# A change to a kernel

A Trainium2 kernel in raw Bass. Each change is traced through the code before it is run; then its result is given, and at the end why.

## The inputs

From the reference program:

~~~python
D_MODEL = 1024
BATCH = 1
SEQ = 512
DEPTH = 2
GRID_W = 64
CTX_LEN = 256
N_MIXERS = 3
DN_ALPHA = (2 * DEPTH) ** 0.25
DN_BETA = (8 * DEPTH) ** -0.25
LN_EPS = 1e-5
RK_HEAD = 64
RK_HEADS = D_MODEL // RK_HEAD
RK_DECAY_LORA = 64
RK_ICLR_LORA = 64
RK_GATE_LORA = 128
RK_DECAY_SCALE = math.exp(-0.5)
RK_GN_EPS = 64e-5
POOL_WINDOWS = (2, 4, 8, 16)
POOL_GROUP = D_MODEL // len(POOL_WINDOWS)
GDN_HEAD = 128
GDN_HEADS = D_MODEL // GDN_HEAD
GDN_CONV = 4
GDN_CHUNK = 64
GDN_NORM_EPS = 1e-6
GDN_IN = 4 * D_MODEL + 4 * GDN_HEADS
D_FF = 2816
N_EXPERTS = 8
TOP_K = 2
D_FF_EXPERT = 1408
N_RWKV_LAYERS = len(range(0, DEPTH, N_MIXERS))
N_POOL_LAYERS = len(range(1, DEPTH, N_MIXERS))
N_GDN_LAYERS = len(range(2, DEPTH, N_MIXERS))
N_DENSE_LAYERS = len(range(0, DEPTH, 2))
N_MOE_LAYERS = len(range(1, DEPTH, 2))
DEPTH_2 = 1
HEAD_DIM = 64
MIX_WIDTH = D_MODEL
WIDTH_A = MIX_WIDTH // 2
WIDTH_B = MIX_WIDTH - WIDTH_A
N_HEADS_A = WIDTH_A // HEAD_DIM
CONV_WIDTH = 3
def setup_inputs(seed=0):
    out = dict(first_inputs(seed))
    for name, value in second_inputs(seed + 1).items():
        if name != "x":
            out[name + "_2"] = value
    return out
def setup_inputs(seed=0):
    import zlib
    import numpy as np
    out = dict(_drawn_inputs(seed))
    spreads = {}
    factors = {'ctx': 5.675,
     'c_ctx': 5.844,
     'rk_w1': 3.408,
     'rk_w2': 3.507,
     'rk_k_k': 6.218,
     'rk_lnx_g': 3.09,
     'rk_lnx_b': 8.0,
     'moe_router_b': 5.662,
     'norm1_g_2': 3.198,
     'q_norm_a_2': 8.0,
     'k_norm_a_2': 8.0,
     'q_norm_b_2': 8.0,
     'k_norm_b_2': 8.0,
     'lambda_q1_2': 3.799,
     'lambda_k1_2': 3.555,
     'lambda_q2_2': 4.277,
     'lambda_k2_2': 3.64,
     'conv_b_2': 5.056}
    for name, (base, spread) in spreads.items():
        noise = np.random.default_rng([zlib.crc32(name.encode()), seed]).standard_normal(out[name].shape)
        drawn = base * np.exp(spread * noise) if base else spread * noise
        out[name] = jnp.asarray(drawn.astype(out[name].dtype))
    for name, factor in factors.items():
        out[name] = (out[name] * factor).astype(out[name].dtype)
    return out
~~~

## The kernel

This version passes the check below. Parts that the changes do not touch are left out, as marked.

~~~python
from contextlib import ExitStack
import numpy as np
from concourse import mybir
from concourse.bass import AP, IndirectOffsetOnAxis, ds
F32 = mybir.dt.float32
I32 = mybir.dt.int32
F32R = mybir.dt.float32r
ALU = mybir.AluOpType
ACT = mybir.ActivationFunctionType
AX = mybir.AxisListType.X
P = 128
D = 1024
KT = D // P
SEQ = 512
CTX = 256
TOK = CTX + SEQ
# ... lines 17 to 34 left out
CH = 64
NCH = TOK // CH
# ... lines 37 to 42 left out
COLS = {}
# ... lines 44 to 50 left out
CONST = {}
# ... lines 52 to 58 left out
class Marks:
    def __init__(self, sem, names, first=0):
        self.sem, self.names, self.next, self.first = sem, list(names), 0, first
        assert len(set(self.names)) == len(self.names)
    def at(self, name, it=0):
        return it * len(self.names) + self.names.index(name) + (1 + self.first)
    def trips(self, it):
        return it * len(self.names) + self.first
    def begin(self, eng):
        eng.sem_inc(self.sem, self.first)
# ... lines 69 to 72 left out
class Ring:
    def __init__(self, nc, ctx):
        with nc.sbuf_tensor("w_ring_parts", [P, SLOTS * SLOT], F32R) as self.parts:
            pass
        self.all = ctx.enter_context(nc.sbuf_tensor("w_ring", [P, SLOTS * SLOT], F32))
# ... lines 78 to 95 left out
class Split:
    def __init__(self, nc, ctx, ring, name, width):
        self.nc, self.ring, self.width = nc, ring, width
        hi, lo = (ctx.enter_context(nc.sbuf_tensor(f"sb_{q}_{name}", [P, SLOTS, width], F32R)) for q in ("hi", "lo"))
        self.hi, self.lo = ([t[:, s, :] for s in range(SLOTS)] for t in (hi, lo))
# ... lines 101 to 104 left out
    def rest(self, dve, s, trip):
        dve.wait_ge(self.ring.rounded[s], self.ring.splits[s] + trip + 1)
        w = self.ring.buf[s][:, 0:self.width]
        self.nc.vector.tensor_tensor(self.lo[s], w, self.hi[s].bitcast(F32), ALU.subtract).then_inc(self.ring.split[s], 1)
    def project(self, pe, ps, n, m_tiles, k_tiles, hi, lo, entered):
        ring = self.ring
        def body(s, trip, c):
            pe.wait_ge(ring.split[s], ring.splits[s] + trip + 1)
            pe.wait_ge(ring.drained[s], ring.drained_at(s, trip - 1))
            for m in range(m_tiles):
                out = ps[:, 2 * s + m, :]
                for k in range(k_tiles):
                    at = (k * m_tiles + m) * P
                    w_hi = self.hi[s][:, at:at + P]
                    w_lo = self.lo[s][:, at:at + P]
                    if c == 0 and m == 0:
                        pe.wait_ge(entered[0], entered[1] + k + 1)
                    pe.matmul(out, w_hi, lo(k), start=(k == 0), stop=False)
# ... lines 123 to 131 left out
class Stream:
    EARLY, HALF = 9, FT // 2
    def __init__(self, kernel, ctx, name, up=FT):
        self.nc, self.ring, self.name, self.UP = kernel.nc, kernel.ring, name, up
        self.hi, self.lo = ([ctx.enter_context(self.nc.sbuf_tensor(f"sb_{q}_{name}{i}", [P, 2 * KT * P], F32R)) for i in range(2)]
                            for q in ("hi", "lo"))
# ... lines 138 to 146 left out
        n, at, width = self.where(item)
        before = item - 2
# ... lines 149 to 156 left out
    def rest(self, dve, item):
        n, at, width = self.where(item)
        dve.wait_ge(self.w_hi, item + 1)
        self.nc.vector.tensor_tensor(self.lo[item % 2][:, 0:width], self.ring.buf[n % SLOTS][:, at:at + width],
                                     self.hi[item % 2][:, 0:width].bitcast(F32), ALU.subtract).then_inc(self.w_lo, 1)
    def up(self, pe, ps, n, hi, lo, entered=None):
        ring, s, w_hi, w_lo = self.ring, n % SLOTS, self.hi[n % 2], self.lo[n % 2]
        pe.wait_ge(self.w_lo, n + 1)
        pe.wait_ge(ring.drained[s], ring.drained_at(s, n // SLOTS - 1))
        for m in range(2):
            out = ps[:, 2 * s + m, :]
            for k in range(KT):
# ... lines 169 to 171 left out
                pe.matmul(out, w_hi[:, at:at + P], lo(k), start=(k == 0), stop=False)
# ... lines 173 to 175 left out
    def down(self, pe, ps, c, hi, lo):
# ... lines 177 to 180 left out
        for b in range(2):
            item = self.UP + 2 * c + b
            w_hi, w_lo = self.hi[item % 2], self.lo[item % 2]
            pe.wait_ge(self.w_lo, item + 1)
            for i in range(self.HALF):
# ... lines 186 to 188 left out
                pe.matmul(out, w_hi[:, at:at + P], lo(k), start=(k == 0), stop=False)
# ... lines 190 to 196 left out
    def hidden_rest(self, dve, k, x, lo, hi):
        dve.wait_ge(self.x_hi, k + 1)
        self.nc.vector.tensor_tensor(lo, x, hi.bitcast(F32), ALU.subtract).then_inc(self.x_lo, 1)
class Entry:
    def __init__(self, kernel, ctx, name, src, own, gamma, beta, layer, scale, shift, SQ, R, H, HH=None, HL=None):
# ... lines 202 to 211 left out
        self.dve_m = kernel.marks(name + "_dve", (["s01", "s23", "s03"] + [f"c{k}" for k in range(KT)] if center else
                                                  ["q7", "q6", "s67", "q5", "s57"]) + ["by"] + ["scaled"] * center + ["plus", "rec"]
# ... lines 214 to 219 left out
    def tensor(self, pe, idle=None):
        ps, src, SQ, mean = self.k.ps, self.src, self.SQ, self.k.con("mean")
        if self.center:
            for x, part in enumerate((src[:, 6, :], src[:, 7, :], SQ[:, 2, :], SQ[:, 0, :])):
# ... lines 224 to 238 left out
        S, dve_m, act_m = self.nc.scalar, self.dve_m, self.act_m
# ... lines 240 to 249 left out
        S, dve_m, act_m = self.nc.scalar, self.dve_m, self.act_m
# ... lines 251 to 262 left out
    def vector_sums(self, dve, weights):
        V, SQ, R, src, own, dve_m, act_m, ps = (self.nc.vector, self.SQ, self.R, self.src, self.own, self.dve_m, self.act_m, self.k.ps)
# ... lines 265 to 287 left out
        V.reciprocal(R[:, :], R[:, :]).then_inc(*dve_m.did("rec"))
        dve.wait_ge(dve_m.sem, dve_m.at("rec"))
# ... lines 290 to 306 left out
class Norm:
    def __init__(self, kernel, src, gamma, beta, layer, scale, shift, SQ, R):
# ... lines 309 to 311 left out
        self.pe_m, self.act_m, self.dve_m, self.pool_m = (Marks(sem, names, at) for sem, names, at in zip(kernel.norm_sems, (
            ["mean", "var"], [f"q{k}" for k in tiles] + ["root"] + [f"x{k}" for k in tiles],
            ["s01", "s23", "s03"] + [f"c{k}" for k in tiles] + ["rec"] + [f"n{k}" for k in tiles] + [f"h{k}" for k in tiles],
# ... lines 315 to 319 left out
    def tensor(self, pe, idle):
        ps, src, SQ, mean = self.k.ps, self.src, self.SQ, self.k.con("mean")
        for x, part in enumerate((src[:, 6, :], src[:, 7, :], SQ[:, 2, :], SQ[:, 0, :])):
# ... lines 323 to 334 left out
        S, src, dve_m, act_m = self.nc.scalar, self.src, self.dve_m, self.act_m
# ... lines 336 to 345 left out
    def vector(self, dve, weights):
        V, src, SQ, R, ps, dve_m, act_m = self.nc.vector, self.src, self.SQ, self.R, self.k.ps, self.dve_m, self.act_m
# ... lines 348 to 356 left out
        V.reciprocal(R[:, :], R[:, :]).then_inc(*dve_m.did("rec"))
        dve.wait_ge(dve_m.sem, dve_m.at("rec"))
# ... lines 359 to 382 left out
def project(pe, ring, ps, n, m_tiles, k_tiles, moving, width=BANK, between=None):
# ... lines 384 to 393 left out
class Kernel:
# ... lines 395 to 398 left out
    def sb(self, ctx, name, *shape):
        return ctx.enter_context(self.nc.sbuf_tensor("sb_" + name, [P, *shape], F32))
    def right(self, ctx, name):
        return ctx.enter_context(self.nc.sbuf_tensor("sb_" + name, [P, KT, SEQ], F32, side="right"))
    def before(self, name, *shape):
        with self.nc.sbuf_tensor(f"sb_{name}", [P, *shape], F32) as early:
            pass
        return early
    def shared(self, ctx, name, *shape):
        with self.nc.sbuf_tensor(f"sb_{name}", [P, *shape], F32) as whole:
            pass
        return whole, ctx.enter_context(self.nc.sbuf_tensor(f"sb_{name}_rest", [P, *shape], F32R))
    def marks(self, name, names, first=0):
        return Marks(self.sem(name), names, first)
    def sem(self, name):
        sem = self.nc.alloc_semaphore(name=name)
# ... lines 415 to 439 left out
            self.ps = ctx.enter_context(nc.psum_tensor("ps", [P, 8, BANK], F32))
# ... lines 441 to 475 left out
    def opening(self, h, xx, xk, xv, xr, TW, TA, TG, s_wr, KV1, s_kst, XKL, XVL, XVH):
        nc, A, ring, ps, mod = self.nc, self.A, self.ring, self.ps, self.mod
        S, V, G = nc.scalar, nc.vector, nc.gpsimd
# ... lines 479 to 498 left out
        with ExitStack() as st:
# ... lines 500 to 504 left out
            first = [ring.buf[s][:, 0:2048] for s in range(3)]
            first += [xk[:, :, :].rearrange("p k n -> p (k n)")[:, i * 2048:(i + 1) * 2048] for i in range(3)]
            first += [xv[:, :, :].rearrange("p k n -> p (k n)")[:, i * 2048:(i + 1) * 2048] for i in range(2)]
# ... lines 508 to 513 left out
            with nc.Block() as block:
                @block.sync
                def _(sp):
                    sp.dma_start(self.par[:, :], A["params"]).then_inc(s_par, 16)
                    for c in range(NADA):
                        sp.dma_start(first[c], A["w_ada"][c]).then_inc(s_in[c], 16)
# ... lines 520 to 539 left out
                def _(pe):
                    pe.wait_ge(s_silu, 2)
                    for c in range(NADA):
                        pe.wait_ge(s_in[c], 16)
                        for kt in range(4):
                            last = pe.matmul(ps[0:2, c // 2, :], self.cs[:, 0, 4 * (c % 2) + kt, :],
                                             first[c][:, kt * BANK:(kt + 1) * BANK],
# ... lines 547 to 556 left out
                    def lora(i, k, src, spans):
                        for b, (c, d) in enumerate(spans):
# ... lines 559 to 574 left out
                    for i, (q, need, src) in enumerate((("w", "xw", xk), ("a", "xa", xv))):
# ... lines 576 to 686 left out
                def _(dve):
                    for i, eps in enumerate((LN_EPS, GN_EPS, RMS_EPS)):
# ... lines 689 to 746 left out
                    for c in range(KT):
# ... lines 748 to 760 left out
                        for turn, cb in enumerate(SCALE_AT.get(c, ())):
                            if turn == 1:
# ... lines 763 to 778 left out
    def pairs(self, TW, TA, TG, YG, xr, s_wr, s_kst):
        nc, A, ring, ps = self.nc, self.A, self.ring, self.ps
        V, S, G = nc.vector, nc.scalar, nc.gpsimd
        N, QUADS = KT, NCH // 4
# ... lines 783 to 790 stand in the diff
            if d == 0:
                return n * CH
# ... lines 793 to 802 stand in the diff
            return p, [4 * q + i for i in range(4)]
        def quad(g):
            p, cur = front(g) if g < NG else (None, [])
            pp, prev = front(g - 1) if g else (None, [])
# ... lines 807 to 812 left out
            out += [(p, f"first{n}") for n in cur]
# ... lines 814 to 820 left out
            for lev in range(LAST + 1):
                for head in "XT":
                    for n in cur:
                        out.append((p, f"{head}{lev}.{n}"))
                        if turns and (head == "X" or n % 4):
                            out.append(turns.pop(0))
                        if head == "T" and lev < LAST:
                            turns.append((p, f"turn{lev}.{n}"))
# ... lines 829 to 834 stand in the diff
                for n in range(turn, turn + 1 + (x in ("Pnorm", "Pg"))):
                    plan.append(("receptance", 0, n))
                turn = n + 1
            plan.append(("feature", 0, x))
        for p in range(N):
            rec = [x for q in range(QUADS) for x in quad(QUADS * p + q)]
            cut = main.index("Gin1") + 1
            ready = [("feature", p + 1, x) for x in main] if p + 1 < N else []
            ended = [("output", p - 1, x) for x in outs] if p else []
            mixed, rest = [], ready[cut:]
            for k, x in enumerate(ended):
                mixed.append(x)
                if x[2][0] in "APG" and rest and k < outs.index("Drec0"):
                    mixed += rest[:1]
                    rest = rest[1:]
            early, after = [("feature", p, x) for x in late] + ready[:cut], mixed + rest
            ends = [sum(len(quad(QUADS * p + j)) for j in range(q + 1)) for q in range(QUADS)]
            quiet = set()
# ... lines 853 to 869 stand in the diff
        plan += [("rec", *x) for x in quad(NG)] + [("output", N - 1, x) for x in outs]
        fronts = [x for kind, p, x in plan if kind == "rec" and p == 0 and x.rstrip("0123456789.") in FRONT]
        links = [x for kind, p, x in plan if kind == "rec" and p == 0 and x not in fronts]
        def following(names, table):
            return [y + x[len(x.rstrip("0123456789.")):] for x in names for y in table.get(x.rstrip("0123456789."), ())]
# ... lines 875 to 878 left out
        dve_f = self.marks("front_dve", following(fronts, {"score": ["LK"], "first": ["first"], "X": ["x"], "turn": ["turn"]}))
# ... lines 880 to 882 left out
        f_pe, f_act, f_dve, f_pool = (self.marks("feat_" + e, [x[1:] for x in feats if x[0] == c])
                                      for e, c in (("pe", "P"), ("act", "A"), ("dve", "D"), ("pool", "G")))
        o_pe, o_act, o_dve, o_pool = (self.marks("out_" + e, [x[1:] for x in outs if x[0] == c])
# ... lines 886 to 889 left out
        with ExitStack() as st:
# ... lines 891 to 907 left out
            VT = ring.all[:, 12 * 512:12 * 512 + 2 * TOK].rearrange("p (u c n) -> p u c n", u=2, c=NCH)
            heads = (slice(0, CH), slice(CH, P))
# ... lines 910 to 920 left out
            def turned(tokens, h):
                return ps[tokens, 4, :].rearrange("p (o h n) -> p o h n", o=4, h=2)[:, :, h, :]
            with nc.Block() as block:
                @block.sync
                def _(sp):
# ... lines 926 to 938 left out
                    for hh in heads:
# ... lines 940 to 947 left out
                    for p in range(2, N):
                        sp.wait_ge(f_pool.sem, f_pool.at("coefin", p - 2))
                        sp.wait_ge(f_pe.sem, f_pe.at("g", p - 2))
                        sp.wait_ge(f_dve.sem, f_dve.at("bonus", p - 2))
# ... lines 952 to 957 left out
                def _(pool):
                    def feature(x, p):
                        u = p % 2
                        k, r, ex, sg, Pi, v = k2[:, u, :], r2[:, u, :], EX[:, p % 3], SG[:, u], PI[:, u], V2[:, u, :]
                        def act(name):
                            pool.wait_ge(f_act.sem, f_act.at(name, p))
                        def own(name):
                            pool.wait_ge(f_pool.sem, f_pool.at(name, p))
                        if x == "kq":
                            pool.wait_ge(s_kw[u], 32 * (p // 2 + 1))
                            if p:
                                pool.wait_ge(f_dve.sem, f_dve.at("kkn", p - 1))
                            return G.tensor_scalar(kq[:, :], k, par(4, p), None, ALU.mult)
                        if x == "ex0":
                            pool.wait_ge(f_dve.sem, f_dve.at("scan0.2", p))
# ... lines 973 to 975 left out
                        if x == "ex1":
                            pool.wait_ge(f_dve.sem, f_dve.at("scan1.2", p))
# ... lines 978 to 983 left out
                        if x == "kka":
                            pool.wait_ge(f_dve.sem, f_dve.at("kkn", p))
# ... lines 986 to 1013 left out
                    def output(x, p):
                        u = p % 2
                        def act(name):
                            pool.wait_ge(o_act.sem, o_act.at(name, p))
                        if x == "y":
                            pool.wait_ge(act_c.sem, act_c.at(f"Y{NCH - 1}", p))
                            if p:
# ... lines 1021 to 1027 stand in the diff
                            pool.wait_ge(f_dve.sem, f_dve.at("bonus", p))
                            return G.tensor_tensor(YS[:, 1, :], YS[:, 1, :], BON[:, u], ALU.add)
                        pool.wait_ge(o_pool.sem, o_pool.at("bonus", p))
                        return G.tensor_tensor(YG[:, p, :], YS[:, 1, :], GT[:, u], ALU.mult)
# ... lines 1032 to 1056 left out
                def _(pe):
                    def feature(x, p):
                        u = p % 2
                        W = W2[:, u, :]
                        def act(name, q=p):
                            pe.wait_ge(f_act.sem, f_act.at(name, q))
                        def both(lhsT, src):
                            for b in range(2):
                                last = pe.matmul(ps[:, 6 + b, 0:H6], lhsT, src[:, b * H6:(b + 1) * H6], start=True, stop=True)
                            return last
# ... lines 1067 to 1073 stand in the diff
                            act("w0")
                            return both(W[:, P:2 * P], TW)
                        if x == "a0":
                            act("w1")
# ... lines 1078 to 1085 left out
                        if x == "g":
                            act("root")
                            if p >= 2:
                                pe.wait_ge(o_dve.sem, o_dve.at("yc", p - 2))
                            return pe.matmul(ps[:, 6, :], W[:, 4 * P:5 * P], TG[:, :], start=True, stop=True)
                        if x == "v":
# ... lines 1092 to 1094 left out
                                pe.wait_ge(o_act.sem, o_act.at("root", p - 2))
                            for c in range(NCH // 2):
                                last = pe.transpose(ps[:, 6 + c // 3, c % 3 * P:(c % 3 + 1) * P], V2[:, u, c * P:(c + 1) * P],
                                                    self.con("id"))
# ... lines 1099 to 1112 stand in the diff
                        pe.wait_ge(o_act.sem, o_act.at("sq", p))
                        if p + 1 < N:
                            pe.wait_ge(f_dve.sem, f_dve.at("bonus", p + 1))
                        return pe.matmul(ps[:, 7, :], self.con("hmean"), YS[:, 0, :], start=True, stop=True)
                    for kind, p, x in plan:
# ... lines 1118 to 1132 left out
                        if kind == "output":
                            if x[0] == "P":
                                output(x[1:], p).then_inc(*o_pe.did(x[1:]))
                                if p == N - 1 and x == "Pvar":
# ... lines 1137 to 1139 left out
                        if head in ("first", "turn"):
# ... lines 1141 to 1146 left out
                        def at(d):
                            return slice(chunk_at(n, d), chunk_at(n, d) + CH)
                        if head == "score":
# ... lines 1150 to 1160 left out
                            for d in range(2):
                                for o, w in ((0, FB), (2, FK)):
                                    for hh in heads:
# ... lines 1164 to 1170 left out
                        elif head == "trans":
# ... lines 1172 to 1179 left out
                            for d in range(2):
                                first = min(chunk_at(n, d), chunk_at(n + 1, d))
                                for o, w in enumerate((FK, FB)):
                                    to = (2 * d + o) * P
                                    last = pe.transpose(ps[:, 4, to:to + P], w[:, d, first:first + P], ident)
                        elif head == "X":
                            if lev:
                                pe.wait_ge(act_f.sem, act_f.at(f"t{lev - 1}.{n}", p))
                            else:
                                pe.wait_ge(dve_f.sem, dve_f.at(f"first{n}", p))
                            for d in range(2):
                                for hh in heads:
                                    last = pe.matmul(ps[hh, i, d * CH:(d + 1) * CH], M[hh, d, 0, :], tb[hh, d, 0, :],
                                                     start=True, stop=True)
                        elif head == "T":
                            pe.wait_ge(dve_f.sem, dve_f.at(f"x{lev}.{n}", p))
                            if lev:
                                pe.wait_ge(dve_f.sem, dve_f.at(f"turn{lev - 1}.{n}", p))
                            else:
                                pe.wait_ge(pool_f.sem, pool_f.at(f"firstT{n}", p))
                            for d in range(2):
                                to = 256 + d * CH
                                for hh in heads:
                                    w, src = (tb[hh, d, 1, :], x2[hh, d, :]) if lev < LAST else (x2[hh, d, :], tb[hh, d, 1, :])
                                    last = pe.matmul(ps[hh, i, to:to + CH], w, src, start=True, stop=True)
                        elif head == "W":
# ... lines 1206 to 1212 stand in the diff
                                    last = pe.matmul(ps[hh, 5, to:to + CH], M[hh, d, 2, :], VT[hh, u, chunk_at(n, d) // CH, :], start=True, stop=(n == 0))
                                if n:
                                    for hh in heads:
                                        last = pe.matmul(ps[hh, 5, to:to + CH], FA[hh, d, at(d)], Zb[hh, n % 2, d, :],
                                                         start=False, stop=True)
                        elif head == "U":
                            pe.wait_ge(act_c.sem, act_c.at(f"W{n}", p))
                            for d in range(2):
                                to = 2 * P + d * CH
                                for hh in heads:
                                    last = pe.matmul(ps[hh, 5, to:to + CH], tb[hh, d, 1, :], Ws[hh, d, :], start=True, stop=True)
                        elif head == "Z":
                            pe.wait_ge(act_c.sem, act_c.at(f"U{n}", p))
                            for d in range(2):
                                to = 3 * P + d * CH
                                for hh in heads:
                                    pe.matmul(ps[hh, 5, to:to + CH], tr[d][hh, 0, :], VT[hh, u, chunk_at(n, d) // CH, :], start=True, stop=False)
                                if n:
                                    for hh in heads:
                                        pe.matmul(ps[hh, 5, to:to + CH], ident[hh, hh], Zb[hh, n % 2, d, :], start=False, stop=False)
                                for hh in heads:
                                    last = pe.matmul(ps[hh, 5, to:to + CH], tr[d][hh, 1, :], Us[hh, d, :], start=False, stop=True)
                        elif head == "Y":
# ... lines 1236 to 1238 left out
                            for d in range(2):
                                to = d * CH
                                c = chunk_at(n, d) - CTX
                                for hh in heads:
                                    pe.matmul(ps[hh, 4, to:to + CH], Zb[hh, n % 2, d, :], FR[hh, d, c:c + CH], start=True, stop=False)
                                for hh in heads:
                                    pe.matmul(ps[hh, 4, to:to + CH], VT[hh, u, chunk_at(n, d) // CH, :], M[hh, d, 3, :], start=False, stop=False)
                                for hh in heads:
# ... lines 1247 to 1249 left out
                def _(act):
                    def feature(x, p):
# ... lines 1252 to 1278 left out
                        if x == "rk":
                            act.wait_ge(s_r2[u], 16 * (p // 2 + 1))
                            act.wait_ge(f_dve.sem, f_dve.at("kkn", p))
# ... lines 1282 to 1286 left out
                            return S.activation(GT[:, u], ps[:, 6, :], ACT.Copy)
                        if x == "Pe":
                            act.wait_ge(f_act.sem, f_act.at("P1", p))
                            if p >= 2:
# ... lines 1291 to 1307 stand in the diff
                            return S.activation(EX[:, p % 3, d, :], EX[:, p % 3, d, :], ACT.Exp, scale=-DECAY)
                        if x.startswith("Pi"):
                            return S.activation(PI[:, u, d, :], cs[:, d, :], ACT.Exp, scale=DECAY)
                        act.wait_ge(f_act.sem, f_act.at(f"Pi{d}", p))
                        return S.activation(cs[:, d, :], cs[:, d, :], ACT.Exp, scale=-DECAY)
                    def output(x, p):
                        if x == "sq":
                            act.wait_ge(o_dve.sem, o_dve.at("yc", p))
# ... lines 1316 to 1321 left out
                    for kind, p, x in plan:
# ... lines 1323 to 1330 left out
                        if kind == "feature":
                            if x[0] == "A":
                                feature(x[1:], p).then_inc(*f_act.did(x[1:]))
# ... lines 1334 to 1340 left out
                        if head == "trans":
                            act.wait_ge(pe_f.sem, pe_f.at(x, p))
                            for b, tokens in enumerate(heads):
                                for h, hh in enumerate(heads):
                                    last = S.activation(TR[hh, s, i + b].rearrange("p d o n -> p (d o) n"), turned(tokens, h), ACT.Copy)
# ... lines 1346 to 1368 left out
                def _(dve):
                    def feature(x, p):
                        u = p % 2
                        if x.startswith("scan"):
                            d, c = int(x[4]), int(x[6])
                            lo, hi = SC_CUTS[c]
                            if c == 0:
                                if p == 0:
                                    dve.wait_ge(s_scan, 16)
                                dve.wait_ge(f_act.sem, f_act.at(f"w{d}", p))
                                if p:
                                    dve.wait_ge(f_pool.sem, f_pool.at("R", p - 1))
                                    dve.wait_ge(f_act.sem, f_act.at("Pe", p - 1))
# ... lines 1382 to 1392 stand in the diff
                        if p >= 2:
                            dve.wait_ge(o_pool.sem, o_pool.at("ated", p - 2))
                        return V.tensor_tensor(BON[:, u], ps[:, 7, :], V2[:, u, CTX:TOK], ALU.mult)
                    def output(x, p):
# ... lines 1397 to 1399 left out
                        lo, hi = OUT_CUTS[int(x[3])]
                        dve.wait_ge(o_act.sem, o_act.at("root", p))
                        return V.reciprocal(YS[:, 0, lo:hi], YS[:, 0, lo:hi])
                    V.tensor_scalar(OMKA[:, :], self.par[:, pair0:pair0 + 72].rearrange("p (a b) -> p a b", b=9)[:, :, 5],
                                    -1.0, 1.0, ALU.mult, ALU.add).then_inc(s_omka, 1)
                    for kind, p, x in plan:
                        if kind == "receptance":
                            continue
                        if kind == "feature":
                            if x[0] == "D":
                                feature(x[1:], p).then_inc(*f_dve.did(x[1:]))
                            continue
                        if kind == "output":
                            if x[0] == "D":
                                output(x[1:], p).then_inc(*o_dve.did(x[1:]))
# ... lines 1415 to 1431 left out
                        elif head == "first":
                            dve.wait_ge(pool_f.sem, pool_f.at(f"firstT{n}", p))
                            V.transpose(TB[:, s, i, :, 0, :], TB[:, s, i, :, 1, :]).then_inc(*dve_f.did(x))
                        elif head == "turn":
# ... lines 1436 to 1468 left out
        nc, ring, ps, X = self.nc, self.ring, self.ps, self.X
# ... lines 1470 to 1553 left out
        nc, A, ring, ps, H, X, mod = self.nc, self.A, self.ring, self.ps, self.H, self.X, self.mod
        S, V = nc.scalar, nc.vector
# ... lines 1556 to 1703 left out
    def pool(self):
        nc, ring, ps, X, T = self.nc, self.ring, self.ps, self.X, self.T
        V, S = nc.vector, nc.scalar
# ... lines 1707 to 1710 left out
        s_w, s_pe, s_a, s_zero = (self.sem(f"pool_{q}") for q in ("w", "done", "scaled", "edges"))
# ... lines 1712 to 1715 left out
        with ExitStack() as st:
# ... lines 1717 to 1724 left out
            with nc.Block() as block:
# ... lines 1726 to 1760 left out
                def _(dve):
# ... lines 1762 to 1767 left out
                    for g in groups:
                        dve.wait_ge(act_m.sem, act_m.at(f"h{2 * g + 1}"))
                        a = pad[:, 2 * g:2 * g + 2, :, :]
                        for i, (lo, back, ahead) in enumerate(((1, 1, 0), (2, 1, 1), (4, 2, 2), (8, 4, 4))[0:g + 1]):
# ... lines 1772 to 1775 left out
                            for j in range(2):
                                last = V.tensor_tensor(b[:, j, :, lo:hi], a[:, j, :, lo - back:hi - back],
                                                       a[:, j, :, lo + ahead:hi + ahead], ALU.add)
# ... lines 1779 to 1795 left out
                    for x, m in enumerate(order):
# ... lines 1797 to 1809 left out
    def experts(self):
        nc, A, ring, ps, H = self.nc, self.A, self.ring, self.ps, self.H
# ... lines 1812 to 1814 left out
        route = self.marks("router_dve", ["number", "flat", "lg", "gt", "eq", "eqlow", "beats", "rank", "first", "sel", "second", "max", "shift",
# ... lines 1816 to 1818 left out
                                          "num", "den", "rec", "gate", "ga0", "ga1", "gb0", "gates"])
        s_exp, s_number, s_lt = self.sem("router_exp"), self.sem("row_numbers"), self.sem("logits_turned")
        V, S = nc.vector, nc.scalar
# ... lines 1822 to 1842 left out
        with ExitStack() as st:
            def parted(name, *shape):
                return (st.enter_context(nc.sbuf_tensor(f"sb_{name}_{q}", [P, *shape], F32R)) for q in ("hi", "lo"))
# ... lines 1846 to 1849 left out
            with nc.sbuf_tensor("sb_moe_w_first", [P, SLOT], F32):
# ... lines 1851 to 1858 left out
            rank, E, Z, mx, first, second, sel, row, tmp, tmp2, tmp3, tmp4, jump = (
# ... lines 1860 to 1874 left out
            with nc.Block() as block:
# ... lines 1876 to 1917 left out
                def _(pe):
# ... lines 1919 to 1929 left out
                    def three(out, x_hi, x_lo, w_hi, w_lo, first, end):
                        pe.matmul(out, x_lo, w_hi, start=first, stop=False)
# ... lines 1932 to 2066 left out
                def _(dve):
# ... lines 2068 to 2106 left out
                    V.tensor_scalar(first[:, :, :], rank[:, :, :], 0.5, None, ALU.is_lt).then_inc(*did("first"))
                    V.tensor_scalar(sel[:, :, :], rank[:, :, :], 1.5, None, ALU.is_lt).then_inc(*did("sel"))
                    mine("sel")
                    V.tensor_tensor(second[:, :, :], sel[:, :, :], first[:, :, :], ALU.subtract).then_inc(*did("second"))
# ... lines 2111 to 2160 left out
                    V.tensor_tensor(tmp3[:, :, :], row[:, :, :], first[:, :, :], ALU.mult).then_inc(*did("ra0"))
# ... lines 2162 to 2176 left out
                    V.reciprocal(mx[:, :, 1:2], mx[:, :, 1:2]).then_inc(*did("rec"))
                    mine("rec")
                    V.tensor_tensor(E[:, :, :], E[:, :, :], mx[:, :, 1:2].broadcast_to([P, TT, NE]), ALU.mult).then_inc(*did("gate"))
                    mine("gate")
                    V.tensor_tensor(tmp[:, :, :], E[:, :, :], first[:, :, :], ALU.mult).then_inc(*did("ga0"))
# ... lines 2182 to 2232 left out
    def collect(self):
        nc, A, ps, T, X = self.nc, self.A, self.ps, self.T, self.X
        V, S = nc.vector, nc.scalar
# ... lines 2236 to 2239 left out
        with nc.Block() as block:
            @block.gpsimd
            def _(pool):
                for t in range(TT):
                    for c, buf in enumerate((YA, YB)):
# ... lines 2245 to 2278 left out
    def attention(self):
        nc, A, ring, ps, X, T, H, mod = self.nc, self.A, self.ring, self.ps, self.X, self.T, self.H, self.mod
        V, S = nc.vector, nc.scalar
        with ExitStack() as st:
            NORM = self.before("qkv_squares", KT + 1, SEQ)
            QK = self.sb(st, "qk", 16, SEQ)
            VV = self.sb(st, "vv", 2, TT, BANK)
# ... lines 2286 to 2288 left out
            O = self.B0
            self.heads(QK, VV, lam, O, s_g)
# ... lines 2291 to 2294 left out
    def qkv(self, QK, VV, lam, NORM, s_g):
        nc, A, ring, ps, H = self.nc, self.A, self.ring, self.ps, self.H
        V, S = nc.vector, nc.scalar
        NV = 4
        s_vo, s_sq, s_sum, s_root, s_rec = (self.sem(f"qkv_{q}") for q in ("vout", "sq", "sums", "root", "rec"))
# ... lines 2300 to 2305 left out
        with nc.sbuf_tensor("sb_qkv_hh", [P, KT, SEQ], F32R, side="right") as HH:
            with nc.sbuf_tensor("sb_qkv_hl", [P, KT, SEQ], F32R, side="right") as HL:
                pass
        self.T, self.B0 = self.right(self.t, "t_more"), self.right(self.b, "b0_more")
        with ExitStack() as st:
# ... lines 2311 to 2315 left out
            with nc.Block() as block:
# ... lines 2317 to 2337 left out
                def _(pe):
                    def three(out, x_hi, x_lo, w_hi, w_lo, first, end):
                        pe.matmul(out, x_hi, w_lo, start=first, stop=False)
                        pe.matmul(out, x_lo, w_hi, start=False, stop=False)
                        return pe.matmul(out, x_hi, w_hi, start=False, stop=end)
                    def values(c, tiles):
                        half = c % 2
                        for q in tiles:
                            for k in range(4):
                                kt, at = 4 * half + k, k * BANK
                                last = three(ps[:, 4 + q, :], HH[:, kt, q * P:(q + 1) * P], HL[:, kt, q * P:(q + 1) * P],
                                             flow.hi[c % 2][:, at:at + BANK], flow.lo[c % 2][:, at:at + BANK],
                                             half == 0 and k == 0, half == 1 and k == 3)
                        return last
                    def squares(lo, hi):
                        for i in range(lo, hi):
# ... lines 2354 to 2356 left out
                    def spreads(lo):
                        for i in range(lo, lo + 4):
# ... lines 2359 to 2363 left out
                    for c in range(NQ):
# ... lines 2365 to 2367 left out
                        for m in range(2):
                            for k in range(KT):
# ... lines 2370 to 2372 left out
                                last = three(ps[:, 2 * s + m, :], flow.hi[c % 2][:, at:at + P], flow.lo[c % 2][:, at:at + P],
# ... lines 2374 to 2465 left out
    def heads(self, QK, VV, lam, O, s_g):
        nc, ps = self.nc, self.ps
        V, S, G = nc.vector, nc.scalar, nc.gpsimd
# ... lines 2469 to 2472 left out
        def due(step, lag):
# ... lines 2474 to 2476 left out
        for n in steps:
            (t, kind, q), (t1, kind1, q1) = due(n, 0), due(n, 1)
            (t2, kind2, q2), (t3, kind3, q3) = due(n, LAG_TURN), due(n, LAG_PV)
            (t5, kind5, q5), (t6, kind6, q6), (t7, kind7, q7) = due(n, LAG_SUM), due(n, LAG_SUM + 1), due(n, LAG_SUM + 2)
# ... lines 2481 to 2486 left out
            dve_names += [f"rec{t6}.{x}" for x in range(2)] * ((kind6, q6) == (1, 3))
            dve_names += [f"rec{t7}.{x}" for x in range(2, 4)] * ((kind7, q7) == (1, 3))
# ... lines 2489 to 2494 left out
        with ExitStack() as st:
# ... lines 2496 to 2504 left out
            heads = (slice(0, 64), slice(64, P))
            def last_of(t, kind):
                return units.index((t, kind, TT - 1))
            with nc.Block() as block:
# ... lines 2509 to 2519 left out
                def _(pool):
# ... lines 2521 to 2525 left out
                    for n in steps:
                        (t, kind, q), (t1, kind1, q1) = due(n, 0), due(n, 1)
# ... lines 2528 to 2543 left out
                def _(pe):
                    for n in steps:
                        (t, kind, q), (t2, kind2, q2), (t3, kind3, q3) = due(n, 0), due(n, LAG_TURN), due(n, LAG_PV)
                        if t is not None:
# ... lines 2548 to 2551 left out
                            for h, hh in enumerate(heads):
# ... lines 2553 to 2570 left out
                        if t3 is not None:
# ... lines 2572 to 2577 left out
                            for k in range(TT):
# ... lines 2579 to 2582 left out
                                for h, hh in enumerate(heads):
# ... lines 2584 to 2586 left out
                        t5, kind5, q5 = due(n, LAG_SUM)
# ... lines 2588 to 2593 left out
                def _(act):
                    for n in steps:
                        (t, kind, q), (t2, kind2, q2), (t3, kind3, q3) = due(n, 0), due(n, LAG_TURN), due(n, LAG_PV)
# ... lines 2597 to 2617 left out
                        t5, kind5, q5 = due(n, LAG_SUM)
# ... lines 2619 to 2623 left out
                def _(dve):
# ... lines 2625 to 2630 left out
                    def inverse(t, at):
                        for x in at:
                            w = slice(x * P, (x + 1) * P)
                            V.reciprocal(R[:, w], R[:, w]).then_inc(*dve_m.did(f"rec{t}.{x}"))
                    for n in steps:
                        (t, kind, q), (t1, kind1, q1), (t2, kind2, q2) = due(n, 0), due(n, 1), due(n, LAG_TURN)
                        (t6, kind6, q6), (t7, kind7, q7) = due(n, LAG_SUM + 1), due(n, LAG_SUM + 2)
# ... lines 2638 to 2665 left out
                        if (kind7, q7) == (1, 3):
                            inverse(t7, (2, 3))
                            dve.wait_ge(dve_m.sem, dve_m.at(f"rec{t7}.3"))
# ... lines 2669 to 2676 left out
    def convffn(self):
        nc, A, ring, ps, X, H, mod = self.nc, self.A, self.ring, self.ps, self.X, self.H, self.mod
        V, S = nc.vector, nc.scalar
# ... lines 2680 to 2684 left out
        with ExitStack() as st:
# ... lines 2686 to 2693 left out
            HL = self.h.enter_context(nc.sbuf_tensor("sb_conv_hl", [P, KT, SEQ], F32R, side="right"))
# ... lines 2695 to 2705 left out
            with nc.Block() as block:
# ... lines 2707 to 2758 left out
                def _(dve):
                    enter.vector(dve, lambda: flow.rest(dve, 0))
                    dve.wait_ge(s_pc, 16)
                    for c in range(FT):
# ... lines 2763 to 2773 left out
                        for n, tap in enumerate((0, 2)):
# ... lines 2775 to 2799 left out
def _constants():
    c = np.zeros((P, NCONST), np.float32)
    def put(name, a):
        lo, hi = CONST[name]
        c[:, lo:hi] = a.reshape(P, hi - lo)
# ... lines 2805 to 2827 left out
def _layout(z):
    g = {k: np.asarray(v) for k, v in z.items()}
    par = np.zeros((P, NCOL), np.float32)
    def put(name, a):
        lo, hi = COLS[name]
        par[0:a.shape[0], lo:hi] = a
# ... lines 2834 to 2862 left out
    def side(x, y):
# ... lines 2864 to 2866 left out
    a["w_kv"] = side(g["rk_w_rkv"][0, 1], g["rk_w_rkv"][0, 2])
    a["w_r"] = _blocks(g["rk_w_rkv"][0, 0], 2 * P)
    a["w_ffn13"] = side(g["ffn_w1"][0], g["ffn_w3"][0])
# ... lines 2870 to 2894 left out
    a["w_up"] = side(up[:, :FF], up[:, FF:])
# ... lines 2896 to 2899 left out
def _buckets():
# ... lines 2901 to 2903 left out
    large = 7 + np.searchsorted(edge, n, side="right")
# ... lines 2905 to 2927 left out
~~~

## The check

Each version is built for the chip and then run in the instruction-level simulator with its race detector on. The run must end, and the outputs must be finite and agree with the reference within bounds. A version can fail by a data race, a semaphore race, a deadlock, NaN or inf, wrong values, a read of memory that it has not written, or a refusal by the build. The simulator fills memory that was never written with NaN and refuses most reads of bytes that still belong to an earlier tile. The race detector takes semaphore waits and drains, with what follows from them, as order. Queue order serves between TensorE's matmuls and transposes, except in the row-tile case below; on another engine it does not order a compute instruction's write after an earlier compute instruction's read, whatever the distance. It also counts as data races, when nothing orders them, two engines on one PSUM bank and 32-partition quadrant, reads included; two matmuls from different row tiles of one tiling mode into one bank and quadrant; and two Pool instructions in which different Q7 cores both read or both write the same 16 partitions, the cores being counted from each operand's start partition. A wait on an engine's compute instruction covers its earlier compute instructions. Most reads of SBUF or PSUM bytes last written under another tensor's name are refused, padding included.

## Change 1, to the kernel above

~~~diff
--- before.py
+++ after.py
@@ -783,8 +783,8 @@
         NG, LAST, H6, MASKS = N * QUADS, 4, TOK // 2, 12
         FRONT = ("score", "trans", "first", "X", "T", "turn")
         SC_CUTS = ((0, 256), (256, 512), (512, 768))
-        REC_CUTS = tuple((a, a + P) for a in range(0, TOK, P))
-        OUT_CUTS = tuple((a, a + P) for a in range(0, SEQ, P))
+        REC_CUTS = tuple((a, a + CH) for a in range(0, TOK, CH))
+        OUT_CUTS = tuple((a, a + CH) for a in range(0, SEQ, CH))
         def lat(n):
             return n >= CCH
         def chunk_at(n, d):
@@ -793,10 +793,10 @@
             return (CCH - 1 - n) * CH if n < CCH else (NCH - 1 - (n - CCH)) * CH
         main = ["Pw0", "Aw0", "-", "Pw1", "Aw1", "Dscan0.0", "Gkq", "Pa0", "Aa0", "Dscan0.1", "Pa1", "Aa1", "Dscan0.2", "Gex0",
                 "Asq", "Dscan1.0", "Pnorm", "Dscan1.1", "Aroot", "Dscan1.2", "Gex1", "Drec0", "Gin1", "Drec1", "Drec2",
-                "Drec3", "Drec4", "Drec5", "Dkkn", "APx0", "APi0", "APx1", "APi1", "AP0", "Gkka", "AP1", "APe", "GA", "Pg",
-                "Ag", "Pv", "Av", "GB", "Akd0", "Akd1", "Ark", "Gkdk", "GK", "GR", "Gkds", "Gcoefin"]
+                "Drec3", "Drec4", "Drec5", "Drec6", "Drec7", "Drec8", "Drec9", "Drec10", "Drec11", "Dkkn", "APx0", "APi0", "APx1", "APi1", "AP0", "Gkka", "AP1", "APe", "GA", "Pg",
+                "Ag", "Pv", "Av0", "Av1", "Av2", "Av3", "GB", "Akd0", "Akd1", "Ark", "Gkdk", "GK", "GR", "Gkds", "Gcoefin"]
         late = ["Pcoef", "Dbonus"]
-        outs = ["Gy", "Pmean", "Dyc", "Asq", "Pvar", "Aroot", "Drec0", "Drec1", "Drec2", "Drec3", "Gyn", "Aaff", "Gbonus",
+        outs = ["Gy", "Pmean", "Dyc", "Asq", "Pvar", "Aroot", "Drec0", "Drec1", "Drec2", "Drec3", "Drec4", "Drec5", "Drec6", "Drec7", "Gyn", "Aaff", "Gbonus",
                 "Gated"]
         def front(g):
             p, q = divmod(g, QUADS)
@@ -829,6 +829,7 @@
                     if links:
                         out += links.pop(0)
             return out
+        behind = {"Pmean": ("Gy", 8), "Pvar": ("Asq", 4), "Dbonus": ("Pcoef", 3), "Pw0": ("Dbonus", 5)}
         plan, turn = [], 0
         for x in main:
             if x in ("Pw0", "Pw1", "Pa0", "Pa1", "Pnorm", "Pg"):
@@ -853,17 +854,19 @@
             for q in range(QUADS):
                 start = ends[q - 1] if q else 0
                 quiet |= {i for i in range(start, ends[q]) if rec[i][1].rstrip("0123456789.") in FRONT[:3]} | set(range(ends[q] - 6, ends[q]))
-            first, turn, stop = 4, ends[0], len(rec) - 16
-            done = [0, 0]
+            first, turn, stop = 8, ends[0], len(rec) - 16
+            done, at_step = [0, 0], {}
             for i, x in enumerate(rec):
                 for at, (side, lo, hi) in enumerate(((early, first, turn - 8), (after, turn, stop))):
                     due = len(side) * min(max(i - lo, 0), hi - lo) // (hi - lo)
                     if at and done[0] < len(early):
                         continue
-                    while done[at] < len(side) and (done[at] < due and (side[done[at]][2][0] != "G" or i not in quiet)
+                    while done[at] < len(side) and i - at_step.get(behind.get(side[done[at]][2], ("", 0))[0], -P) >= behind.get(
+                            side[done[at]][2], ("", 0))[1] and (done[at] < due and (side[done[at]][2][0] != "G" or i not in quiet)
                                                     or done[at] and side[done[at]][2] in ("Aw0", "Aw1", "Aa0", "Aa1")
                                                     and side[done[at] - 1][2] == "P" + side[done[at]][2][1:]):
                         plan.append(side[done[at]])
+                        at_step[side[done[at]][2]] = i
                         done[at] += 1
                 plan.append(("rec", *x))
             assert done == [len(early), len(after)]
@@ -1021,7 +1024,7 @@
                                 pool.wait_ge(o_pool.sem, o_pool.at("ated", p - 1))
                             return G.tensor_tensor(YS[:, 0, :], Y[:, 0, :], Y[:, 1, :], ALU.add)
                         if x == "yn":
-                            pool.wait_ge(o_dve.sem, o_dve.at("rec3", p))
+                            pool.wait_ge(o_dve.sem, o_dve.at("rec7", p))
                             return G.tensor_tensor(YS[:, 0, :], YS[:, 0, :], YS[:, 1, :], ALU.mult)
                         if x == "bonus":
                             act("aff")
@@ -1067,7 +1070,7 @@
                         if x == "w0":
                             pe.wait_ge(s_kw[u], 32 * (p // 2 + 1))
                             if p:
-                                act("v", p - 1)
+                                act("v3", p - 1)
                                 pe.wait_ge(f_dve.sem, f_dve.at("bonus", p - 1))
                             return both(W[:, 0:P], TW)
                         if x == "w1":
@@ -1099,14 +1102,14 @@
                             return last
                         if p >= 2:
                             pe.wait_ge(o_act.sem, o_act.at("root", p - 2))
-                        act("v")
+                        act("v3")
                         pe.wait_ge(f_pool.sem, f_pool.at("coefin", p))
                         return pe.matmul(ps[:, 7, :], self.con("hsum"), t1[:, 0:SEQ], start=True, stop=True)
                     def output(x, p):
                         if x == "mean":
                             pe.wait_ge(o_pool.sem, o_pool.at("y", p))
                             if p + 2 < N + 1 and p + 1 < N:
-                                pe.wait_ge(f_act.sem, f_act.at("v", p + 1))
+                                pe.wait_ge(f_act.sem, f_act.at("v3", p + 1))
                                 if p + 2 < N:
                                     pe.wait_ge(f_act.sem, f_act.at("root", p + 2))
                             return pe.matmul(ps[:, 6, :], self.con("hmean"), YS[:, 0, :], start=True, stop=True)
@@ -1206,7 +1209,7 @@
                             if n:
                                 pe.wait_ge(dve_c.sem, dve_c.at(f"z{n - 1}", p))
                             else:
-                                pe.wait_ge(f_act.sem, f_act.at("v", p))
+                                pe.wait_ge(f_act.sem, f_act.at("v3", p))
                             for d in range(2):
                                 to = d * CH
                                 for hh in heads:
@@ -1291,17 +1294,15 @@
                                 act.wait_ge(dve_c.sem, dve_c.at(f"z{NCH - 2}", p - 2))
                             S.activation(PE2[:, u, 0, :], cs[:, 0, :].rearrange("p (c t) -> p c t", t=CH)[:, :, CH - 1], ACT.Copy)
                             return S.activation(PE2[:, u, 1, :], cs[:, 1, :].rearrange("p (c t) -> p c t", t=CH)[:, :, 0], ACT.Copy)
-                        if x == "v":
+                        if x[0] == "v":
+                            parity, side = divmod(int(x[1]), 2)
                             pe("v")
                             if p >= 2:
                                 act.wait_ge(pe_c.sem, pe_c.at(f"Y{NCH - 1}", p - 2))
-                            for parity, tokens in enumerate(heads):
-                                for side, hh in enumerate(heads):
-                                    last = S.activation(
-                                        VT[hh, u, :, :].rearrange("p (g c q) n -> p g c q n", g=2, c=3, q=2)[:, :, :, parity, :],
-                                        ps[tokens, 6:8, 0:3 * P].rearrange("p g (c h n) -> p g c h n", c=3, h=2)[:, :, :, side, :],
-                                        ACT.Copy)
-                            return last
+                            return S.activation(
+                                VT[heads[side], u, :, :].rearrange("p (g c q) n -> p g c q n", g=2, c=3, q=2)[:, :, :, parity, :],
+                                ps[heads[parity], 6:8, 0:3 * P].rearrange("p g (c h n) -> p g c h n", c=3, h=2)[:, :, :, side, :],
+                                ACT.Copy)
                         d = int(x[-1])
                         act.wait_ge(f_pool.sem, f_pool.at(("ex0", "in1")[d], p))
                         if x.startswith("Px"):
@@ -1382,11 +1383,11 @@
                             return V.tensor_tensor_scan(cs[:, d, lo:hi], scan[:, lo:hi], SG[:, u, d, lo:hi], 0.0,
                                                         ALU.mult, ALU.add)
                         if x.startswith("rec"):
-                            lo, hi = REC_CUTS[int(x[3])]
+                            lo, hi = REC_CUTS[int(x[3:])]
                             dve.wait_ge(f_act.sem, f_act.at("root", p))
                             return V.reciprocal(kk[:, lo:hi], kk[:, lo:hi])
                         if x == "kkn":
-                            dve.wait_ge(f_dve.sem, f_dve.at("rec5", p))
+                            dve.wait_ge(f_dve.sem, f_dve.at("rec11", p))
                             return V.scalar_tensor_tensor(out=kk[:, :], in0=kk[:, :], scalar=1e12, in1=kq[:, :], op0=ALU.min, op1=ALU.mult)
                         dve.wait_ge(f_pe.sem, f_pe.at("coef", p))
                         dve.wait_ge(s_v[u], 16 * (p // 2 + 1))
~~~

### Trace

1. The hunks in order.
   - Cuts: `REC_CUTS` and `OUT_CUTS` step by `CH` = 64 instead of 128. They index `kk` over 768 columns and `YS[:, 0, :]` over 512.
   - Name lists: `main` gains `Drec6`..`Drec11`, and `Av` becomes `Av0`..`Av3`. `outs` gains `Drec4`..`Drec7`. The mark counts of `f_dve`, `f_act` and `o_dve` grow.
   - New table `behind`, and in the planning loop `first` = 8, the dictionary `at_step`, and one more condition in the `while`.
   - Pool `yn` waits for `rec7`.
   - PE waits in `w0`, `coef`, `mean` and `W` name `v3`; they guard PSUM banks 6 and 7, and `VT`.
   - ACT: the `v` loop of four activations becomes one activation per name.
   - DVE: `int(x[3:])` in the feature branch, and `kkn` waits for `rec11`.

2. Cuts against names. 768/64 = 12 pieces, `rec0`..`rec11`; 512/64 = 8 pieces, `rec0`..`rec7`. Does a two-digit name go astray? The feature branch reads `int(x[3:])`: `rec0` gives (0,64), `rec6` (384,448), `rec11` (704,768). The output branch still has `OUT_CUTS[int(x[3])]`, but its largest name is `rec7`, giving (448,512). All columns are covered once in both. The pieces are disjoint and in place, so no piece reads another's result.

3. Who waits for the reciprocals? `kkn` has `dve.wait_ge(f_dve.sem, f_dve.at("rec11", p))`, the last piece in `main` order; that covers the eleven before it on the same engine. `yn` waits `o_dve.at("rec7", p)`, likewise the last. Each feature piece waits for `f_act` `root`, each output piece for `o_act` `root`. `Aroot` of the next trip, writing over `kk`, is guarded in lines left out, and its order relative to `kkn` in the plan is unchanged.

4. Mark counts. The DVE features are now 6 scans, 12 recs, `kkn` and `bonus`: 20 a trip. For `at` to be right, increments must come in name order. The plan for pair p places `late` of p before `ready[:cut]` of p+1, then the rest of p+1 in order; `mixed += rest[:1]; rest = rest[1:]` keeps that order. `cut` is `main.index("Gin1") + 1` = 23, so `Drec0` falls before it and `Drec1` on after it, as the new list is written. In `mixed`, the A, P or G outputs ahead of `Drec0` are `Gy`, `Pmean`, `Asq`, `Pvar`, `Aroot`: five feature items, `Drec1`..`Drec5`, are interleaved in order. The counts agree. Each semaphore is raised by one engine only, through `did`.

5. The four `v` activations. `divmod(int(x[1]), 2)`: v0 gives parity 0, side 0; v1 gives 0,1; v2 gives 1,0; v3 gives 1,1. The old nest had parity outer over `tokens` and side inner over `hh`; the new `VT[heads[side], ...]` and `ps[heads[parity], ...]` give the same four copies, in the same order. Operand shapes, dtype and engine are those of the old copies: ScalarE reading PSUM and writing SBUF, which the Trainium skill allows. Does `x[0] == "v"` catch another ACT name? The A names are w, a, sq, root, Px, Pi, P0, P1, Pe, g, kd, rk and v; only the four match. `side` is assigned inside `feature`, so it is local there and does not disturb the planning loop's `side`.

6. Each of the four waits `pe("v")` and, for p >= 2, `Y11` of p-2. Can PE write bank 6 or 7 while v1 to v3 are still reading? By the Trainium skill's PSUM page, two engines on one bank and quadrant collide, so this must be ordered. The next writers of 6 and 7 after `Pv` of p+1 are: `coef` of p+1, with `act("v3")`; `w0` of p+2, with `act("v3", p - 1)`, here p+1; and output `mean` of p, with `f_act.at("v3", p + 1)`. Outputs of p-1 stand in `mixed`, ahead of `Pg` and `Pv`. `var` of p follows `mean` of p on PE. All wait for the last of the four.

7. `VT` readers: W for n = 0 waits `f_act.at("v3", p)`, and all four copies lie before it. Z and Y come after W on PE, through U's wait on `act_c`. Rewriting `VT` of the same u waits `Y11` of p-2. Other ACT items may now come between v0 and v3, but they belong to other marks; `f_act` sees only the four. No semaphore is met by a part of the work.

8. The plan loop: can an item never be placed, so that `assert done == [len(early), len(after)]` fails? For p < 7, `early` has 2 + 23 = 25 items and the window is from 8 to `ends[0]` - 8. `Pcoef` is placed when `due` reaches 1. `Dbonus` needs i at least 3 past it, `Pw0` at least 5 past `Dbonus`. These cost at most a few steps more than the even spread, and `due` goes on growing, so the `while` then catches up; past `hi`, `due` equals 25. G items blocked in the last six steps are taken in the next quad at a step that is not quiet.

9. `after` for p from 1 to 6 has 18 + 37 = 55 items. `Pmean` waits until 8 steps past `Gy`, `Pvar` until 4 past the output `Asq`. The name `Asq` is also in `early`; does the old entry release `Pvar` wrongly? The output's `Asq` comes before `Pvar` in the same list and overwrites `at_step["Asq"]`, so the gap is counted from the right one. From `stop` = len(rec) - 16, everything is due, and ten steps remain outside the last six for the G tail. Pair 7 has 2 early and 18 after items. The default `-P` lets items without an entry pass, since i + 128 >= 0. `at_step` is fresh for each p.

10. Does a delay put a producer behind its consumer on the in-order plan? The moved items and their waits:
   - `Pw0` of p+1 needs `bonus` of p (earlier in `early`) and `v3` of p (placed in pair p-1).
   - `Pmean` of p-1 needs `root` of p+1, in `early`; `if at and done[0] < len(early): continue` forces that first.
   - `Pvar` of p-1 needs `bonus` of p, also in `early`.
   - `Pg` of p+1 needs `yc` of p-1, and `Pnorm` stays in `early`.
   - `Gy` of p-1 needs `Y11`, which lies in quad 0 of pair p, and `after` starts only past `ends[0]`.
   - Score and W of pair p+1 need features all placed in pair p, as the assert holds.
   Every wait listed here names an earlier plan item, so no cycle arises among these.

11. Does later placement loosen an order that lay only in plan position? The printed pairs on banks 6 and 7, `BON` (`ated` of p-2), `kq` (`kkn` of p-1) and `cs` (`R`, `Pe`) are held by semaphores, not by distance. A wait in left-out lines naming `v` or `rec5` by its old meaning cannot be judged; an old `v` would not be in the names, an old `rec5` would be.

12. Weighing. No fault is met in the printed lines. The riskiest new access is ACT's spread-out read of banks 6 and 7 by `v0`..`v3` against the next matmul there; it is closed by `act("v3", p - 1)`, `act("v3")` and `f_act.at("v3", p + 1)`. The values are the same arithmetic in smaller pieces. The forecast is a pass; what remains is the left-out waits.

Verdict before the run: it passes the check (chance of passing: 92 in 100).

### Result

The version passed the check. It also gave the right result on a Trainium2 chip.

## Why change 1 passed

A near version failed with a data race:

~~~text
RaceCondition: Single-core race (core 0)
READ(sb_kk) without proper synchronization with prior op WRITE(sb_kk) which is DVE instruction #175, but this READ is only synchronized with DVE instructions through #166.
Prior Instruction I-14796 : DVE Reciprocal wait:S[feat_act]>=6 out=[dt.float32@sb_kk_set+64:[[768, 128], [1, 64]]] in=[dt.float32@sb_kk_set+64:[[768, 128], [1, 64]]]  update:S[feat_dve]++1
Current Instruction I-14814 : DVE Reciprocal wait:S[feat_act]>=6 out=[dt.float32@sb_kk_set+64:[[768, 128], [1, 64]]] in=[dt.float32@sb_kk_set+64:[[768, 128], [1, 64]]]  update:S[feat_dve]++1
~~~

From that version to this one:

~~~diff
--- before.py
+++ after.py
@@ -1384,5 +1384,5 @@
                                                         ALU.mult, ALU.add)
                         if x.startswith("rec"):
-                            lo, hi = REC_CUTS[int(x[3])]
+                            lo, hi = REC_CUTS[int(x[3:])]
                             dve.wait_ge(f_act.sem, f_act.at("root", p))
                             return V.reciprocal(kk[:, lo:hi], kk[:, lo:hi])
~~~

The change cuts the reciprocal of `kk` into twelve pieces, so the names reach two digits. The place where it breaks most easily is the index of the piece. `lo, hi = REC_CUTS[int(x[3:])]` keeps it right: `rec10` and `rec11` give (640, 704) and (704, 768), disjoint from every other piece.

The near version has `int(x[3])` there, so `rec1`, `rec10` and `rec11` all take (64, 128). Its message shows two DVE Reciprocals in place on `sb_kk_set+64`, 64 columns wide, both waiting only `S[feat_act]>=6`. The message does not number the pieces; likely they are `rec1` and `rec10`. The later one reads what the earlier wrote, with no wait on `feat_dve` that covers it.

The message gives the rule: the read was synchronized with DVE only through #166, while the write was #175. The Trainium skill's VectorE page says that AWS's compiler likewise treats a same-engine read after a write as needing a semaphore. With that cure alone columns 640 to 767 would still lack their reciprocal (not run).

In this version the pieces share no byte, `kkn` waits for `rec11`, and the four copies of `v` are covered by waits for `v3`.

The trace in hindsight. The forecast was right. Step 2 decided it: it ran the slice `int(x[3:])` for `rec6` and `rec11`, found the pieces disjoint, and saw that the output branch's one-digit `int(x[3])` suffices up to `rec7`. Steps 5 to 7 close the split copies of `v`.

The counts of step 9 hold. The new `outs` has 18 names, and `late` two. The new `main` has 60 names and `cut` is 23, which leaves 37, so "18 + 37 = 55 items" is right.

Steps 3 and 11 left the waits in omitted lines open; the pass settles them for the simulator and the stated chip run for its result.

To carry over. When a change splits an in-place instruction into more than ten pieces numbered from 0, check that the code parsing the piece's name reads every digit, since two pieces on the same columns become an unordered read after write on VectorE.
